# A change to a kernel

A Trainium2 kernel in Tile for eight cores. Each change is traced through the code before it is run; then its result is given, and at the end why.

## The inputs

From the reference program:

~~~python
D_MODEL = 1024
BATCH = 1
SEQ = 256
DEPTH = 2
CHUNK = 64
WINDOW = 128
WIN_CHUNKS = WINDOW // CHUNK
BAND = (WIN_CHUNKS + 1) * CHUNK
HEAD_DIM = 64
ATTN_WIDTH = D_MODEL // 2
N_Q_HEADS = ATTN_WIDTH // HEAD_DIM
N_KV_HEADS = N_Q_HEADS // 4
KV_WIDTH = N_KV_HEADS * HEAD_DIM
LRU_WIDTH = D_MODEL
LRU_BLOCKS = 16
LRU_BLOCK = LRU_WIDTH // LRU_BLOCKS
CONV_WIDTH = 4
LRU_C = 8.0
N_MEM = 256
MEM_HEADS = 4
MEM_WIDTH = D_MODEL // 2
MEM_HEAD_DIM = MEM_WIDTH // MEM_HEADS
N_BRANCH = 3
D_FF = 11 * D_MODEL // 4
EPS = 1e-6
IN_WIDTH = ATTN_WIDTH + 2 * KV_WIDTH + 2 * LRU_WIDTH + MEM_WIDTH + N_BRANCH * D_MODEL
kernel_name = 'hybrid_swa_rglru_memory_macaron'
~~~

The reference program's inputs, by name, type and shape, before any split over the cores:

~~~text
x: bfloat16 [1, 256, 1024]
mem: bfloat16 [1, 256, 1024]
ffn1_norm: bfloat16 [2, 1024]
ffn1_w_gate: bfloat16 [2, 1024, 2816]
ffn1_w_up: bfloat16 [2, 1024, 2816]
ffn1_w_down: bfloat16 [2, 2816, 1024]
mix_norm: bfloat16 [2, 1024]
w_in: bfloat16 [2, 1024, 6400]
gate_bias: bfloat16 [2, 3072]
attn_sinks: bfloat16 [2, 8]
w_attn_out: bfloat16 [2, 512, 1024]
conv_w: bfloat16 [2, 4, 1024]
conv_b: bfloat16 [2, 1024]
lru_wa: bfloat16 [2, 16, 64, 64]
lru_ba: bfloat16 [2, 1024]
lru_wx: bfloat16 [2, 16, 64, 64]
lru_bx: bfloat16 [2, 1024]
lru_lambda: bfloat16 [2, 1024]
w_lru_out: bfloat16 [2, 1024, 1024]
mem_norm: bfloat16 [2, 1024]
w_mem_kv: bfloat16 [2, 1024, 1024]
w_mem_out: bfloat16 [2, 512, 1024]
w_out: bfloat16 [2, 1024, 1024]
ffn2_norm: bfloat16 [2, 1024]
ffn2_w_gate: bfloat16 [2, 1024, 2816]
ffn2_w_up: bfloat16 [2, 1024, 2816]
ffn2_w_down: bfloat16 [2, 2816, 1024]
final_norm: bfloat16 [1024]
~~~

## The kernel

This version passes the check below.

~~~python
import numpy as np
import concourse.bass as bass
from concourse import mybir
BF = mybir.dt.bfloat16
F16 = mybir.dt.float16
F32 = mybir.dt.float32
I32 = mybir.dt.int32
ALU = mybir.AluOpType
ACTF = mybir.ActivationFunctionType
AX = mybir.AxisListType
CORES = ("core_a", "core_b", "hbm")
G8 = [list(range(8))]
DEPTH = 2
EPS = 1e-6
XR, YR, QK, CQ, VV, GG, WIN = 0, 128, 256, 384, 512, 576, 960
def input_shard_spec():
    return {
        "ffn1_w_gate": (None, None, CORES),
        "ffn1_w_up": (None, None, CORES),
        "ffn1_w_down": (None, CORES, None),
        "ffn2_w_gate": (None, None, CORES),
        "ffn2_w_up": (None, None, CORES),
        "ffn2_w_down": (None, CORES, None),
        "mix_norm": (None, CORES),
        "ffn2_norm": (None, CORES),
        "final_norm": (CORES,),
        "attn_sinks": (None, CORES),
        "w_attn_out": (None, None, CORES),
        "conv_w": (None, None, CORES),
        "conv_b": (None, CORES),
        "lru_wa": (None, CORES, None, None),
        "lru_ba": (None, CORES),
        "lru_wx": (None, CORES, None, None),
        "lru_bx": (None, CORES),
        "lru_lambda": (None, CORES),
        "w_lru_out": (None, None, CORES),
        "w_mem_out": (None, None, CORES),
        "w_out": (None, None, CORES),
    }
def _bias_table():
    q = np.arange(256)
    k = np.arange(256)
    dist = np.abs(q[:, None] - k[None, :]).astype(np.float32)
    dc = q[:, None] // 64 - k[None, :] // 64
    ok = (dc >= 0) & (dc <= 2)
    tab = np.zeros((8, 128, 384), np.float32)
    for h in range(8):
        b = np.where(ok, np.float32(2.0 ** (-(h + 1))) * dist, np.float32(1e30))
        tab[h, :, 0:128] = b[0:128, 0:128]
        tab[h, :, 128:384] = b[128:256, :]
    return tab
def kernel(tc, ins, outs):
    nc = tc.nc
    V, S, PE, GP, SY = nc.vector, nc.scalar, nc.tensor, nc.gpsimd, nc.sync
    NB = 2 * (10 * DEPTH)
    pid = nc.sync.partition_id()
    pidg = nc.gpsimd.partition_id()
    bias_tab = nc.inline_tensor(_bias_table(), name="alibi_bias")
    ident_np = nc.inline_tensor(np.eye(128, dtype=np.float32), name="ident_f32")
    from contextlib import ExitStack
    es = ExitStack()
    with es:
        const = es.enter_context(tc.sbuf_pool(name="const", bufs=1))
        wp = es.enter_context(tc.sbuf_pool(name="wp", bufs=1))
        wf = es.enter_context(tc.sbuf_pool(name="wf", bufs=2))
        evp = es.enter_context(tc.sbuf_pool(name="evp", bufs=1))
        wk = es.enter_context(tc.sbuf_pool(name="wk", bufs=2))
        pp = es.enter_context(tc.psum_pool(name="pp", bufs=8))
        def ps(shape, dt=F32):
            return pp.tile(shape, dt, name="ps", tag="ps")
        bufs = {}
        for l in range(DEPTH):
            for t in range(2):
                for nm, shp in (("b1", [128, 8, 128]), ("a1", [128, 8, 128]), ("s1", [128, 8, 2]), ("c", [128, 8, 2, 128]),
                                ("d", [128, 8, 128]), ("e", [128, 8, 128]), ("f", [128, 8, 2]), ("b2", [128, 8, 128]),
                                ("a2", [128, 8, 128]), ("s2", [128, 8, 2])):
                    if l == 0:
                        bufs[nm, l, t] = evp.tile(shp, BF, name=f"rx_{nm}_{t}")
                    else:
                        bufs[nm, l, t] = bufs[nm, 0, t]
        cc = es.enter_context(tc.collective(replica_groups=G8, shared_outs=[b[:] for k, b in bufs.items() if k[1] == 0], sems=NB))
        sem_of = {k: i for i, k in enumerate(bufs)}
        def send(key, src, pattern, alltoall=False):
            dst = bufs[key]
            sem = cc.sems[sem_of[key]]
            kw = {"rearrange": pattern} if alltoall else {"repeat": pattern}
            inc = cc.remote_dma_broadcast_einops(dst[:], src, remote_sem=sem, **kw)
            cc.wait_inc(sem, inc, acquire=[dst[:]])
        chain = []
        DEPTHQ = 3
        SYNC = mybir.DependencyInfo(mybir.DependencyClass.Sync, mybir.DependencyReason.DATA)
        def wload(out, in_):
            i = SY.dma_start(out=out, in_=in_)
            if len(chain) >= DEPTHQ:
                tc.add_manual_dep(i.ins, chain[-DEPTHQ].ins.name, SYNC, reason="pace weight loads")
            chain.append(i)
        def rows(ap):
            return ap.rearrange("(k p) n -> p k n", p=128)
        W = {}
        def load_ffn(n, l):
            for nm in ("gate", "up"):
                src = rows(ins[f"ffn{n}_w_{nm}"][l])
                tl = wf.tile([128, 8, 352], BF, name=f"w{nm}", tag=f"w{nm}")
                for k in (0, 4):
                    wload(tl[:, k:k + 4, :], src[:, k:k + 4, :])
                W[nm, n, l] = tl
            tl = wf.tile([128, 3, 1024], BF, name="wdown", tag="wdown")
            src = ins[f"ffn{n}_w_down"][l]
            wload(tl[:, 0:2, :], src[0:256, :].rearrange("(k p) n -> p k n", p=128))
            wload(tl[0:96, 2, :], src[256:352, :])
            W["down", n, l] = tl
        def load_memkv(l):
            tl = wp.tile([128, 8, 192], BF, name=f"wmkv{l}")
            src = rows(ins["w_mem_kv"][l])
            wload(tl[:, :, 0:128], src[:, :, bass.ds(pid // 2 * 128, 128)])
            wload(tl[:, :, 128:192], src[:, :, bass.ds(pid * 64 + 512, 64)])
            W["mkv", l] = tl
        def load_win(l):
            tl = wp.tile([128, 8, WIN], BF, name=f"win{l}")
            src = rows(ins["w_in"][l])
            hm = pid // 2
            for dst, off, n in ((XR, pid * 128 + 768, 128), (QK, pid * 64, 64),
                                (QK + 64, pid // 4 * 64 + 512, 64), (CQ, hm * 128 + 2816, 128),
                                (YR, pid * 128 + 1792, 128), (VV, pid // 4 * 64 + 640, 64), (GG, pid * 128 + 3328, 128),
                                (GG + 128, pid * 128 + 4352, 128), (GG + 256, pid * 128 + 5376, 128)):
                if dst == GG:
                    load_memkv(l)
                wload(tl[:, :, dst:dst + n], src[:, :, bass.ds(off, n)])
            W["in", l] = tl
        def load_br(l):
            tl = wp.tile([128, 8, 128], BF, name=f"wam{l}")
            wload(tl[0:64], ins["w_attn_out"][l].rearrange("(r p) n -> p r n", p=64))
            wload(tl[64:128], ins["w_mem_out"][l].rearrange("(r p) n -> p r n", p=64))
            W["am", l] = tl
            tl = wp.tile([128, 8, 128], BF, name=f"wlru{l}")
            wload(tl[:], rows(ins["w_lru_out"][l]))
            W["lru", l] = tl
            tl = wp.tile([128, 8, 128], BF, name=f"wout{l}")
            wload(tl[:], rows(ins["w_out"][l]))
            W["out", l] = tl
        x_tok = wp.tile([128, 2, 1024], BF, name="x_tok", tag="k4", bufs=3)
        xin = ins["x"][0].rearrange("(t p) n -> p t n", p=128)
        SY.dma_start(out=x_tok[:, 0, :], in_=xin[:, 0, :])
        SY.dma_start(out=x_tok[:, 1, :], in_=xin[:, 1, :])
        x_own = const.tile([128, 2, 128], BF, name="x_own")
        SY.dma_start(out=x_own[:], in_=xin[:, :, bass.ds(pid * 128, 128)])
        identf = const.tile([128, 128], F32, name="identf")
        S.dma_start(out=identf[:], in_=ident_np[:, :])
        prow0 = const.tile([8, 128], BF, name="prow0")
        S.dma_start(out=prow0[:], in_=ins["ffn1_norm"][0].rearrange("(k p) -> k p", p=128))
        prow = const.tile([128, 128], BF, name="prow")
        V.memset(prow[:], 0.0)
        GP.dma_start(out=prow[8:10, :], in_=ins["mix_norm"][:, :])
        GP.dma_start(out=prow[10:12, :], in_=ins["ffn2_norm"][:, :])
        GP.dma_start(out=prow[12:13, :], in_=ins["ffn1_norm"][1:2, bass.ds(pidg * 128, 128)])
        GP.dma_start(out=prow[13:14, :], in_=ins["final_norm"][:].rearrange("(o p) -> o p", o=1))
        GP.dma_start(out=prow[14:22, :], in_=ins["conv_w"].rearrange("l j c -> (l j) c"))
        GP.dma_start(out=prow[22:24, :], in_=ins["conv_b"][:, :])
        GP.dma_start(out=prow[24:26, :], in_=ins["lru_ba"][:, :])
        GP.dma_start(out=prow[26:28, :], in_=ins["lru_bx"][:, :])
        GP.dma_start(out=prow[28:30, :], in_=ins["lru_lambda"][:, :])
        GP.dma_start(out=prow[30:36, :], in_=ins["gate_bias"].rearrange("l (b c) -> (l b) c", b=3)[:, bass.ds(pidg * 128, 128)])
        GP.dma_start(out=prow[36:52, :], in_=ins["mem_norm"].rearrange("l (k p) -> (l k) p", p=128))
        sink_row = const.tile([1, 2], BF, name="sink_row")
        GP.dma_start(out=sink_row[:], in_=ins["attn_sinks"].rearrange("l o -> o l"))
        abias = const.tile([128, 384], F32, name="abias")
        GP.dma_start(out=abias[:], in_=bias_tab[bass.ds(pidg, 1), :, :].rearrange("o p k -> (o p) k"))
        load_ffn(1, 0)
        mem_tok = wp.tile([128, 2, 1024], BF, name="mem_tok", tag="k4", bufs=3)
        wload(mem_tok[:], ins["mem"][0].rearrange("(t p) n -> p t n", p=128))
        load_win(0)
        load_br(0)
        load_ffn(2, 0)
        load_ffn(1, 1)
        load_win(1)
        load_br(1)
        load_ffn(2, 1)
        blk = {}
        for l in range(DEPTH):
            for nm in ("wa", "wx"):
                tl = const.tile([128, 128], BF, name=f"blk_{nm}{l}")
                V.memset(tl[:], 0.0)
                for j in range(2):
                    GP.dma_start(out=tl[64 * j:64 * j + 64, 64 * j:64 * j + 64], in_=ins[f"lru_{nm}"][l, j])
                blk[nm, l] = tl
        identb = const.tile([128, 128], BF, name="identb")
        V.tensor_copy(identb[:], identf[:])
        identh = const.tile([128, 128], F16, name="identh")
        V.tensor_copy(identh[:], identf[:])
        onesf = const.tile([128, 128], F32, name="onesf")
        V.memset(onesf[:], 1.0)
        onesb = const.tile([128, 1], BF, name="onesb")
        V.memset(onesb[:], 1.0)
        onesrow = const.tile([1, 128], BF, name="onesrow")
        V.memset(onesrow[:], 1.0)
        g_ffn1_0 = const.tile([128, 8], F32, name="g_ffn1_0")
        pt = ps([128, 8], BF)
        PE.transpose(pt[:, :], prow0[:], identb[0:8, 0:8])
        V.tensor_copy(g_ffn1_0[:], pt[:])
        par = const.tile([128, 52], F32, name="par")
        def pcol(i):
            return par[:, i:i + 1]
        nsink = const.tile([128, 2], F32, name="nsink")
        cdec = const.tile([128, 2], F32, name="cdec")
        hbias = const.tile([128, 12], F32, name="hbias")
        convd = {}
        def load_params():
            pt = ps([128, 128], BF)
            PE.transpose(pt[:, :], prow[:], identb[:])
            V.tensor_copy(par[:], pt[:, 0:52])
            V.tensor_scalar(hbias[:], par[:, 24:36], 0.5, None, ALU.mult)
            pt = ps([128, 2])
            PE.matmul(pt[:], onesrow[:], sink_row[:], start=True, stop=True)
            V.tensor_scalar(nsink[:], pt[:], -1.0, None, ALU.mult)
        def load_params2():
            nlam = const.tile([128, 2], F32, name="nlam")
            V.tensor_scalar(nlam[:], par[:, 28:30], -1.0, None, ALU.mult)
            absl = const.tile([128, 2], F32, name="absl")
            V.tensor_tensor(absl[:], par[:, 28:30], nlam[:], ALU.max)
            el = const.tile([128, 2], F32, name="el")
            S.activation(el[:], absl[:], ACTF.Exp, scale=-1.0)
            sp = const.tile([128, 2], F32, name="sp")
            S.activation(sp[:], el[:], ACTF.Ln, bias=1.0)
            V.scalar_tensor_tensor(sp[:], nlam[:], 0.0, sp[:], ALU.max, ALU.add)
            V.tensor_scalar(cdec[:], sp[:], -4.0, None, ALU.mult)
            for l in range(DEPTH):
                for j in range(4):
                    cd = const.tile([128, 128], BF, name=f"convd{l}{j}")
                    V.tensor_scalar(cd[:], identb[:], pcol(14 + 4 * l + j), None, ALU.mult)
                    convd[l, j] = cd
        K1, K2 = 0.703952253, 2.38924456
        RC = 0.5 * K1 ** 3 * 32.0
        def rsqrt(x):
            y = wk.tile([128, 1], I32, name="nr_y0")
            V.tensor_scalar(y[:], x[:].bitcast(I32), -0.5, float(0x5F1FFFF9), ALU.mult, ALU.add)
            y = y[:].bitcast(F32)
            t = wk.tile([128, 1], F32, name="nr_t")
            V.scalar_tensor_tensor(t[:], y, x[:], y, ALU.mult, ALU.mult)
            z = wk.tile([128, 1], F32, name="nr_z")
            V.scalar_tensor_tensor(z[:], t[:], -K2, y, ALU.add, ALU.mult)
            V.scalar_tensor_tensor(t[:], z[:], x[:], z[:], ALU.mult, ALU.mult)
            r = wk.tile([128, 1], F32, name="nr_r", bufs=4)
            V.scalar_tensor_tensor(r[:], t[:], -3.0 / K1 ** 2, z[:], ALU.add, ALU.mult)
            return r
        def tok_sumsq(src):
            junk = wk.tile([128, 1024], BF, name="tn_junk", tag="k2", bufs=4)
            ss = wk.tile([128, 1], F32, name="tn_ss")
            S.activation(junk[:], src, ACTF.Square, accum_out=ss[:])
            return ss
        def tok_norm(src, ss):
            V.tensor_scalar(ss[:], ss[:], 1024 * EPS, None, ALU.add)
            r = rsqrt(ss)
            xn = wk.tile([128, 1024], F16, name="tn_xn", tag="k2", bufs=4)
            V.tensor_scalar(xn[:], src, r[:], RC, ALU.mult, ALU.mult)
            return xn
        xres = [const.tile([128, 128], F32, name=f"xres{t}") for t in range(2)]
        h0 = [wk.tile([128, 8, 128], F16, name=f"h0_{t}", bufs=1) for t in range(2)]
        def prep_x(t, ss):
            xn = tok_norm(x_tok[:, t, :], ss)
            p = ps([128, 8, 128], F16)
            for k in range(8):
                PE.transpose(p[:, k, :], xn[:, 128 * k:128 * k + 128], identh[:])
            for k in range(8):
                if k % 2 == 0:
                    S.activation(h0[t][:, k, :], p[:, k, :], ACTF.Copy, scale=g_ffn1_0[:, k:k + 1])
                else:
                    V.tensor_scalar(h0[t][:, k, :], p[:, k, :], g_ffn1_0[:, k:k + 1], None, ALU.mult)
            p = ps([128, 128], BF)
            PE.transpose(p[:], x_own[:, t, :], identb[:])
            S.copy(xres[t][:], p[:])
        kmem, vmem = {}, {}
        def mem_norm_T():
            ss = [tok_sumsq(mem_tok[:, t, :]) for t in range(2)]
            mT = wp.tile([128, 8, 256], F16, name="memT", tag="k4", bufs=3)
            for t in range(2):
                xn = tok_norm(mem_tok[:, t, :], ss[t])
                p = ps([128, 8, 128], F16)
                for k in range(8):
                    PE.transpose(p[:, k, :], xn[:, 128 * k:128 * k + 128], identh[:])
                S.copy(mT[:, :, 128 * t:128 * t + 128], p[:])
            return mT
        def mem_kv(l, mT):
            w = wp.tile([128, 8, 192], F16, name="wkv")
            for k in range(8):
                V.tensor_scalar(w[:, k, :], W["mkv", l][:, k, :], pcol(36 + 8 * l + k), None, ALU.mult)
            p = ps([128, 256])
            for k in range(8):
                PE.matmul(p[:], w[:, k, 0:128], mT[:, k, :], start=(k == 0), stop=(k == 7))
            kt = const.tile([128, 256], F16, name=f"kmem{l}")
            S.copy(kt[:], p[:])
            p = ps([128, 2, 64])
            for m in range(2):
                for k in range(8):
                    PE.matmul(p[:, m, :], mT[:, k, 128 * m:128 * m + 128], w[:, k, 128:192],
                              start=(k == 0), stop=(k == 7))
            vt = const.tile([128, 2, 64], F16, name=f"vmem{l}")
            S.activation(vt[:], p[:], ACTF.Copy, scale=1.0 / RC)
            kmem[l], vmem[l] = kt, vt
        STAT = {"a1": "s1", "e": "f", "a2": "s2"}
        def stats(key):
            return bufs[(STAT[key[0]],) + key[1:]]
        def norm_dve(key):
            ss = wk.tile([128, 1], F32, name="ss")
            V.tensor_reduce(ss[:], stats(key)[:], AX.XY, ALU.add)
            r = rsqrt(ss)
            dg = wk.tile([128, 128], F32, name="dg")
            V.tensor_scalar(dg[:], identf[:], r[:], RC, ALU.mult, ALU.mult)
            return r, dg
        def norm_bc(dg):
            p = ps([128, 128])
            PE.matmul(p[:], onesf[:], dg[:], start=True, stop=True)
            rb = wk.tile([128, 128], F32, name="rb", bufs=4)
            S.copy(rb[:], p[:])
            return rb
        def x_send(t, key, gcol):
            msg = wk.tile([128, 128], BF, name="msgx")
            V.tensor_scalar(msg[:], xres[t][:], pcol(gcol), None, ALU.mult)
            send(key, msg[:], "R p f -> S p R f")
        def x_stats(t, key):
            sq = wk.tile([128, 128], BF, name="sq")
            S.activation(sq[:], xres[t][:], ACTF.Square)
            p = ps([128, 1])
            PE.matmul(p[:], sq[:], onesb[:], start=True, stop=True)
            hl = wk.tile([128, 2], BF, name="hl")
            V.tensor_scalar(hl[:, 0:1], p[:], 128 * EPS, None, ALU.add)
            V.scalar_tensor_tensor(hl[:, 1:2], p[:], 128 * EPS, hl[:, 0:1], ALU.add, ALU.subtract)
            send((STAT[key[0]],) + key[1:], hl[:], "R p f -> S p R f")
        def ffn(n, l, t, key, okey, gcol):
            wg, wu = W["gate", n, l], W["up", n, l]
            rb = None
            if key is None:
                rhs = lambda k: h0[t][:, k, :]
            else:
                ev = bufs[key]
                rhs = lambda k: ev[:, k, :]
                _, dg = norm_dve(key)
            yield "n"
            hid = wk.tile([128, 3, 128], BF, name="hid")
            pgu = {}
            def mm(m, j):
                mw = 128 if m < 2 else 96
                if j == 0:
                    pgu[m] = ps([128, 2, 128])
                w = (wg, wu)[j]
                for k in range(8):
                    PE.matmul(pgu[m][0:mw, j, :], w[:, k, 128 * m:128 * m + mw], rhs(k), start=(k == 0), stop=(k == 7))
            def acts(ms):
                zs, ths = {}, {}
                for m in ms:
                    mw = 128 if m < 2 else 96
                    if rb is not None:
                        z = wk.tile([128, 128], F32, name="z", bufs=4)
                        V.tensor_tensor(z[0:mw], pgu[m][0:mw, 0, :], rb[0:mw], ALU.mult)
                        zs[m] = z[0:mw]
                    else:
                        zs[m] = pgu[m][0:mw, 0, :]
                for m in ms:
                    mw = 128 if m < 2 else 96
                    ths[m] = wk.tile([128, 128], F32, name="th", bufs=4)
                    S.activation(ths[m][0:mw], zs[m], ACTF.Tanh, scale=0.5)
                for m in ms:
                    mw = 128 if m < 2 else 96
                    V.scalar_tensor_tensor(ths[m][0:mw], ths[m][0:mw], 1.0, zs[m], ALU.add, ALU.mult)
                for m in ms:
                    mw = 128 if m < 2 else 96
                    V.tensor_tensor(hid[0:mw, m, :], ths[m][0:mw], pgu[m][0:mw, 1, :], ALU.mult)
            mm(0, 0)
            mm(0, 1)
            yield "a"
            mm(1, 0)
            yield "g"
            if key is not None:
                rb = norm_bc(dg)
            mm(1, 1)
            yield "u"
            acts((0, 1))
            yield "x"
            mm(2, 0)
            mm(2, 1)
            yield "b"
            acts((2,))
            yield "y"
            wd = W["down", n, l]
            part = wk.tile([128, 8, 128], BF, name="part", tag="k2", bufs=4)
            for ci, (a, b) in enumerate(((0, 3), (3, 6), (6, 8))):
                p = ps([128, b - a, 128])
                for m in range(a, b):
                    for k in range(3):
                        kw = 128 if k < 2 else 96
                        PE.matmul(p[:, m - a, :], wd[0:kw, k, 128 * m:128 * m + 128], hid[0:kw, k, :],
                                  start=(k == 0), stop=(k == 2))
                if ci == 1:
                    V.tensor_copy(part[:, a:b, :], p[:])
                else:
                    S.copy(part[:, a:b, :], p[:])
                if ci == 2:
                    send((f"b{n}", l, t), part[:], "R p S f -> S p R f", alltoall=True)
                yield "DEF"[ci]
            ev = bufs[f"b{n}", l, t]
            p = ps([128, 128])
            for r in range(8):
                PE.matmul(p[:], identb[:], ev[:, r, :], start=(r == 0), stop=(r == 7))
            if rb is None:
                V.scalar_tensor_tensor(xres[t][:], p[:], 0.25, xres[t][:], ALU.mult, ALU.add)
            else:
                d = wk.tile([128, 128], F32, name="dx")
                V.scalar_tensor_tensor(d[:], p[:], 0.25, rb[:], ALU.mult, ALU.mult)
                V.tensor_tensor(xres[t][:], xres[t][:], d[:], ALU.add)
            x_send(t, okey, gcol)
            yield "S"
            x_stats(t, okey)
            yield "X"
        xr_all = [const.tile([128, 260], F16, name=f"xr{l}") for l in range(DEPTH)]
        k_all = [const.tile([64, 256], F16, name=f"kk{l}") for l in range(DEPTH)]
        v_all = [const.tile([128, 2, 64], F16, name=f"vv{l}") for l in range(DEPTH)]
        h_all = [const.tile([128, 256], F32, name=f"hh{l}") for l in range(DEPTH)]
        for l in range(DEPTH):
            V.memset(xr_all[l][:, 0:3], 0.0)
        def exp_rows(src, nk, extra, nm):
            m = wk.tile([128, 1], F32, name=f"m_{nm}")
            V.tensor_reduce(m[:], src, AX.X, ALU.min)
            if extra is not None:
                V.tensor_tensor(m[:], m[:], extra, ALU.min)
            p = wk.tile([128, 256], F16, name=f"p_{nm}")
            den = wk.tile([128, 1], F32, name=f"den_{nm}")
            S.activation(p[:, 0:nk], src, ACTF.Exp, bias=m[:], scale=-1.0, accum_out=den[:])
            es_ = None
            if extra is not None:
                es_ = wk.tile([128, 1], F32, name=f"es_{nm}")
                S.activation(es_[:], extra, ACTF.Exp, bias=m[:], scale=-1.0)
            return p, den, es_
        def inv_diag(den, es_, nm):
            if es_ is not None:
                V.tensor_tensor(den[:], den[:], es_[:], ALU.add)
            V.reciprocal(den[:], den[:])
            dgp = wk.tile([128, 128], F16, name=f"dg_{nm}")
            S.activation(dgp[:], identh[:], ACTF.Copy, scale=den[:])
            return dgp
        def flip(p, dgp, nk, nm, eng):
            pT = ps([128, 2, 128])
            for j in range(nk // 128):
                PE.matmul(pT[:, j, :], p[:, 128 * j:128 * j + 128], dgp[:], start=True, stop=True)
            pS = wk.tile([128, 2, 128], F16, name=f"pS_{nm}")
            if eng == "v":
                V.tensor_copy(pS[:, 0:nk // 128, :], pT[:, 0:nk // 128, :])
            else:
                S.copy(pS[:, 0:nk // 128, :], pT[:, 0:nk // 128, :])
            return pS
        def mixer(l, t):
            ev = bufs["a1", l, t]
            w = W["in", l]
            ts = slice(128 * t, 128 * t + 128)
            r, dg = norm_dve(("a1", l, t))
            yield "n"
            def proj(out, c):
                for k in range(8):
                    PE.matmul(out, w[:, k, c:c + 128], ev[:, k, :], start=(k == 0), stop=(k == 7))
            pA = ps([128, 2, 128])
            proj(pA[:, 0, :], XR)
            pB = ps([128, 320])
            proj(pB[:, 0:128], QK)
            yield "p"
            proj(pB[:, 128:256], CQ)
            rb = norm_bc(dg)
            yield "q"
            xr = xr_all[l]
            V.tensor_tensor(xr[:, 3 + 128 * t:131 + 128 * t], pA[:, 0, :], rb[:], ALU.mult)
            q = wk.tile([64, 128], F16, name="q")
            V.tensor_tensor(q[:], pB[0:64, 0:128], rb[0:64], ALU.mult)
            V.tensor_tensor(k_all[l][:, ts], pB[64:128, 0:128], rb[64:128], ALU.mult)
            cq = wk.tile([128, 128], F16, name="cq")
            V.scalar_tensor_tensor(cq[:], pB[:, 128:256], -128.0 ** -0.5, rb[:], ALU.mult, ALU.mult)
            proj(pA[:, 1, :], YR)
            for k in range(8):
                PE.matmul(pB[:, 256:320], ev[:, k, :], w[:, k, VV:VV + 64], start=(k == 0), stop=(k == 7))
            S.activation(v_all[l][:, t, :], pB[:, 256:320], ACTF.Copy, scale=r[:])
            yield "r"
            pC = ps([128, 128])
            b0 = 128 * t
            for j in range(4):
                PE.matmul(pC[:], convd[l, j][:], xr[:, b0 + j:b0 + j + 128], start=(j == 0), stop=(j == 3))
            xc = wk.tile([128, 128], F16, name="xc")
            S.activation(xc[:], pC[:], ACTF.Identity, bias=pcol(22 + l))
            nk = 128 * (t + 1)
            pS_ = ps([128, 512])
            PE.matmul(pS_[:, 0:nk], q[:], k_all[l][:, 0:nk], start=True, stop=True)
            pM = ps([128, 256])
            PE.matmul(pM[:], cq[:], kmem[l][:], start=True, stop=True)
            sc = wk.tile([128, 256], F32, name="sc")
            ab = abias[:, 0:128] if t == 0 else abias[:, 128:384]
            V.scalar_tensor_tensor(sc[:, 0:nk], pS_[:, 0:nk], -0.125, ab, ALU.mult, ALU.add)
            yield "c"
            pG = ps([128, 3, 128])
            proj(pG[:, 0, :], GG)
            pR = ps([128, 2, 128])
            PE.matmul(pR[:, 0, :], blk["wa", l][:], xc[:], start=True, stop=True)
            PE.matmul(pR[:, 1, :], blk["wx", l][:], xc[:], start=True, stop=True)
            tr = wk.tile([128, 128], F32, name="tr")
            S.activation(tr[:], pR[:, 0, :], ACTF.Tanh, bias=hbias[:, l:l + 1], scale=0.5)
            a = wk.tile([128, 128], F32, name="a_l")
            S.activation(a[:], tr[:], ACTF.Exp, bias=cdec[:, l:l + 1], scale=cdec[:, l:l + 1])
            x1 = wk.tile([128, 128], F32, name="x1")
            S.activation(x1[:], a[:], ACTF.Square)
            S.activation(x1[:], x1[:], ACTF.Relu, bias=1.0, scale=-1.0)
            tg = wk.tile([128, 128], F32, name="tg")
            S.activation(tg[:], pR[:, 1, :], ACTF.Tanh, bias=hbias[:, 2 + l:3 + l], scale=0.5)
            yield "G"
            pa, dena, esa = exp_rows(sc[:, 0:nk], nk, nsink[:, l:l + 1], "a")
            pm, denm, _ = exp_rows(pM[:], 256, None, "m")
            proj(pG[:, 1, :], GG + 128)
            yield "e"
            proj(pG[:, 2, :], GG + 256)
            yi = wk.tile([128, 128], I32, name="sq_y")
            s1 = wk.tile([128, 128], F32, name="sq_t")
            s2 = wk.tile([128, 128], F32, name="sq_z")
            u = wk.tile([128, 128], F32, name="u_l")
            yr = wk.tile([128, 128], F32, name="yr")
            y2 = wk.tile([128, 128], F32, name="y2")
            V.tensor_scalar(yi[:], x1[:].bitcast(I32), -0.5, float(0x5F1FFFF9), ALU.mult, ALU.add)
            y0 = yi[:].bitcast(F32)
            V.tensor_tensor(s1[:], y0, y0, ALU.mult)
            V.tensor_tensor(yr[:], pA[:, 1, :], rb[:], ALU.mult)
            S.activation(y2[:], yr[:], ACTF.Square, scale=0.044715 ** 0.5)
            V.tensor_tensor(s1[:], s1[:], x1[:], ALU.mult)
            dga = inv_diag(dena, esa, "a")
            V.scalar_tensor_tensor(s2[:], s1[:], -K2, y0, ALU.add, ALU.mult)
            V.scalar_tensor_tensor(u[:], tg[:], 1.0, xc[:], ALU.add, ALU.mult)
            V.tensor_tensor(s1[:], s2[:], s2[:], ALU.mult)
            dgm = inv_diag(denm, None, "m")
            V.tensor_tensor(s1[:], s1[:], x1[:], ALU.mult)
            V.scalar_tensor_tensor(x1[:], u[:], 0.5 * K1 ** 3, x1[:], ALU.mult, ALU.mult)
            V.scalar_tensor_tensor(s1[:], s1[:], -3.0 / K1 ** 2, s2[:], ALU.add, ALU.mult)
            V.tensor_tensor(x1[:], x1[:], s1[:], ALU.mult)
            V.scalar_tensor_tensor(y2[:], y2[:], 1.0, yr[:], ALU.add, ALU.mult)
            S.activation(y2[:], y2[:], ACTF.Tanh, scale=0.7978845608028654)
            if t == 0:
                V.tensor_copy(x1[:, 0:1], u[:, 0:1])
            hh = h_all[l]
            init = 0.0 if t == 0 else hh[:, 127:128]
            V.tensor_tensor_scan(hh[:, ts], a[:], x1[:], init, ALU.mult, ALU.add)
            V.scalar_tensor_tensor(y2[:], y2[:], 1.0, yr[:], ALU.add, ALU.mult)
            msg = wk.tile([128, 2, 128], BF, name="msgc")
            V.scalar_tensor_tensor(msg[:, 1, :], hh[:, ts], 0.25, y2[:], ALU.mult, ALU.mult)
            yield "N"
            pST = flip(pa, dga, nk, "a", "s")
            pSM = flip(pm, dgm, 256, "m", "s")
            yield "f"
            pO = ps([128, 128])
            for j in range(t + 1):
                PE.matmul(pO[0:64, :], v_all[l][:, j, :], pST[:, j, :], start=(j == 0), stop=(j == t))
            for j in range(2):
                PE.matmul(pO[64:128, :], vmem[l][:, j, :], pSM[:, j, :], start=(j == 0), stop=(j == 1))
            S.activation(msg[:, 0, :], pO[:], ACTF.Copy, scale=RC)
            send(("c", l, t), msg[:], "R p j f -> S p R j f")
            yield "o"
            gz = wk.tile([128, 3, 128], F32, name="gz", bufs=1)
            V.tensor_tensor(gz[:], pG[:], rb[:].unsqueeze(1).to_broadcast([128, 3, 128]), ALU.mult)
            gt = wk.tile([128, 3, 128], F32, name="gt")
            for j in range(3):
                c = 6 + 3 * l + j
                S.activation(gt[:, j, :], gz[:, j, :], ACTF.Tanh, bias=hbias[:, c:c + 1], scale=0.5)
            yield "t"
            ev = bufs["c", l, t]
            p = ps([128, 2, 128])
            pm = ps([128, 128])
            for rr in range(8):
                PE.matmul(p[:, 0, :], W["am", l][0:64, rr, :], ev[0:64, rr, 0, :], start=(rr == 0), stop=(rr == 7))
                PE.matmul(pm[:], W["am", l][64:128, rr, :], ev[64:128, rr, 0, :], start=(rr == 0), stop=(rr == 7))
            m3 = wk.tile([128, 3, 128], F32, name="m3")
            pl = ps([128, 128])
            for rr in range(8):
                PE.matmul(pl[:], W["lru", l][:, rr, :], ev[:, rr, 1, :], start=(rr == 0), stop=(rr == 7))
            V.scalar_tensor_tensor(m3[:, 0, :], gt[:, 0, :], 1.0, p[:, 0, :], ALU.add, ALU.mult)
            V.scalar_tensor_tensor(m3[:, 2, :], gt[:, 2, :], 1.0, pm[:], ALU.add, ALU.mult)
            V.tensor_tensor(m3[:, 0, :], m3[:, 0, :], m3[:, 2, :], ALU.add)
            V.scalar_tensor_tensor(m3[:, 1, :], gt[:, 1, :], 1.0, pl[:], ALU.add, ALU.mult)
            msg = wk.tile([128, 128], BF, name="msgd")
            V.tensor_tensor(msg[:], m3[:, 0, :], m3[:, 1, :], ALU.add)
            send(("d", l, t), msg[:], "R p f -> S p R f")
            yield "B"
            ev = bufs["d", l, t]
            p = ps([128, 128])
            for rr in range(8):
                PE.matmul(p[:], W["out", l][:, rr, :], ev[:, rr, :], start=(rr == 0), stop=(rr == 7))
            V.scalar_tensor_tensor(xres[t][:], p[:], 0.5, xres[t][:], ALU.mult, ALU.add)
            x_send(t, ("e", l, t), 10 + l)
            yield "W"
            x_stats(t, ("e", l, t))
            yield "X"
        def final(t):
            ev = bufs["a2", DEPTH - 1, t]
            ss = wk.tile([128, 1], F32, name="ss")
            V.tensor_reduce(ss[:], stats(("a2", DEPTH - 1, t))[:], AX.XY, ALU.add)
            r = rsqrt(ss)
            rt = wk.tile([128, 1], F32, name="rt")
            V.tensor_scalar(rt[:], r[:], RC, None, ALU.mult)
            p = ps([128, 8, 128], BF)
            for k in range(8):
                PE.transpose(p[:, k, :], ev[:, k, :], identb[:])
            o = wk.tile([128, 8, 128], BF, name="osb", tag="k2", bufs=4)
            V.tensor_scalar(o[:, 0:4, :], p[:, 0:4, :], rt[:], None, ALU.mult)
            S.activation(o[:, 4:8, :], p[:, 4:8, :], ACTF.Copy, scale=rt[:])
            SY.dma_start(out=outs[0][0, 128 * t:128 * t + 128, :], in_=o[:].rearrange("p k f -> p (k f)"))
            yield "Z"
        def half(t):
            for l in range(DEPTH):
                yield from ffn(1, l, t, None if l == 0 else ("a2", l - 1, t), ("a1", l, t), 8 + l)
                yield from mixer(l, t)
                yield from ffn(2, l, t, ("e", l, t), ("a2", l, t), 12 if l == 0 else 13)
            yield from final(t)
        T2 = range(2)
        s0, s1_ = tok_sumsq(x_tok[:, 0, :]), tok_sumsq(x_tok[:, 1, :])
        prep_x(0, s0)
        prep_x(1, s1_)
        halves = [half(t) for t in T2]
        def steps(order):
            for c in order.split():
                got = next(halves[int(c[0])])
                assert got == c[1], (got, c)
        es.enter_context(tc.manual_schedule(engines={
            mybir.EngineType.PE, mybir.EngineType.DVE, mybir.EngineType.Activation, mybir.EngineType.Pool}))
        ffn_order = "0n 0a 0g 0u 1X 0x 0b 0y 1n 1a 1g 0D 0E 0F 1u 1x 1b 0S 1y 1D 0X 1E 1F"
        mix_order = "1S 0n 0p 0q 1X 0r 0c 0G 1n 0e 0N 1p 1q 0f 1r 0o 1c 1G 0t 1e 1N 0B 1f 1o 1t 0W 1B 0X"
        steps("0n 0a 0g 0u 0x 0b 0y 1n 1a 1g 0D 0E 0F")
        load_params()
        steps("1u 1x 1b 1y")
        load_params2()
        steps("1D 1E 1F")
        mT = mem_norm_T()
        mem_kv(0, mT)
        for l in range(DEPTH):
            if l > 0:
                steps("1S " + ffn_order)
            steps(("0S 0X " if l == 0 else "") + mix_order)
            if l == 0:
                mem_kv(1, mT)
            steps("1W " + ffn_order)
        steps("0Z 1S 1X 1Z")
~~~

## The check

Each version is built for the chip and then run in the instruction-level simulator with its race detector on. The run must end, and the outputs must be finite and agree with the reference within bounds. A version can fail by a data race, a semaphore race, a deadlock, NaN or inf, wrong values, a read of memory that it has not written, or a refusal by the build. The simulator fills memory that was never written with NaN and refuses most reads of bytes that still belong to an earlier tile. Tile gives a tile its slot at its first write; tiles of one tag take their slots in the order in which the code first writes them, while other ready work may be reordered; a deadlock over slots is found when the kernel is built.

## Change 1, to the kernel above

~~~diff
--- before.py
+++ after.py
@@ -202,13 +202,14 @@
             return par[:, i:i + 1]
         nsink = const.tile([128, 2], F32, name="nsink")
         cdec = const.tile([128, 2], F32, name="cdec")
-        hbias = const.tile([128, 12], F32, name="hbias")
+        hbias = const.tile([128, 14], F32, name="hbias")
         convd = {}
         def load_params():
             pt = ps([128, 128], BF)
             PE.transpose(pt[:, :], prow[:], identb[:])
             V.tensor_copy(par[:], pt[:, 0:52])
-            V.tensor_scalar(hbias[:], par[:, 24:36], 0.5, None, ALU.mult)
+            V.tensor_scalar(hbias[:, 0:12], par[:, 24:36], 0.5, None, ALU.mult)
+            V.tensor_scalar(hbias[:, 12:14], par[:, 10:12], 0.5, None, ALU.mult)
             pt = ps([128, 2])
             PE.matmul(pt[:], onesrow[:], sink_row[:], start=True, stop=True)
             V.tensor_scalar(nsink[:], pt[:], -1.0, None, ALU.mult)
@@ -296,6 +297,11 @@
             vt = const.tile([128, 2, 64], F16, name=f"vmem{l}")
             S.activation(vt[:], p[:], ACTF.Copy, scale=1.0 / RC)
             kmem[l], vmem[l] = kt, vt
+        FILL = []
+        def fill(n=1):
+            while n and FILL:
+                FILL.pop(0)()
+                n -= 1
         STAT = {"a1": "s1", "e": "f", "a2": "s2"}
         def stats(key):
             return bufs[(STAT[key[0]],) + key[1:]]
@@ -312,13 +318,19 @@
             rb = wk.tile([128, 128], F32, name="rb", bufs=4)
             S.copy(rb[:], p[:])
             return rb
-        def x_send(t, key, gcol):
+        def x_gain(t, gcol):
+            xg = wk.tile([128, 128], F32, name="xg")
+            S.activation(xg[:], xres[t][:], ACTF.Copy, scale=pcol(gcol))
+            return xg
+        def x_send(t, key, gain, d, xg):
             msg = wk.tile([128, 128], BF, name="msgx")
-            V.tensor_scalar(msg[:], xres[t][:], pcol(gcol), None, ALU.mult)
+            V.scalar_tensor_tensor(msg[:], d, gain, xg[:], ALU.mult, ALU.add)
             send(key, msg[:], "R p f -> S p R f")
-        def x_stats(t, key):
+        def x_square(t):
             sq = wk.tile([128, 128], BF, name="sq")
             S.activation(sq[:], xres[t][:], ACTF.Square)
+            return sq
+        def x_stats(t, key, sq):
             p = ps([128, 1])
             PE.matmul(p[:], sq[:], onesb[:], start=True, stop=True)
             hl = wk.tile([128, 2], BF, name="hl")
@@ -389,26 +401,30 @@
                         kw = 128 if k < 2 else 96
                         PE.matmul(p[:, m - a, :], wd[0:kw, k, 128 * m:128 * m + 128], hid[0:kw, k, :],
                                   start=(k == 0), stop=(k == 2))
-                if ci == 1:
-                    V.tensor_copy(part[:, a:b, :], p[:])
-                else:
-                    S.copy(part[:, a:b, :], p[:])
+                S.copy(part[:, a:b, :], p[:])
                 if ci == 2:
                     send((f"b{n}", l, t), part[:], "R p S f -> S p R f", alltoall=True)
+                if ci == 2:
+                    xg = x_gain(t, gcol)
                 yield "DEF"[ci]
+            if rb is None:
+                gq = wk.tile([128, 1], F32, name="gq")
+                V.tensor_scalar(gq[:], pcol(gcol), 0.25, None, ALU.mult)
             ev = bufs[f"b{n}", l, t]
             p = ps([128, 128])
             for r in range(8):
                 PE.matmul(p[:], identb[:], ev[:, r, :], start=(r == 0), stop=(r == 7))
             if rb is None:
+                x_send(t, okey, gq[:], p[:], xg)
                 V.scalar_tensor_tensor(xres[t][:], p[:], 0.25, xres[t][:], ALU.mult, ALU.add)
             else:
                 d = wk.tile([128, 128], F32, name="dx")
                 V.scalar_tensor_tensor(d[:], p[:], 0.25, rb[:], ALU.mult, ALU.mult)
+                x_send(t, okey, pcol(gcol), d[:], xg)
                 V.tensor_tensor(xres[t][:], xres[t][:], d[:], ALU.add)
-            x_send(t, okey, gcol)
+            sq = x_square(t)
             yield "S"
-            x_stats(t, okey)
+            x_stats(t, okey, sq)
             yield "X"
         xr_all = [const.tile([128, 260], F16, name=f"xr{l}") for l in range(DEPTH)]
         k_all = [const.tile([64, 256], F16, name=f"kk{l}") for l in range(DEPTH)]
@@ -464,17 +480,19 @@
             rb = norm_bc(dg)
             yield "q"
             xr = xr_all[l]
-            V.tensor_tensor(xr[:, 3 + 128 * t:131 + 128 * t], pA[:, 0, :], rb[:], ALU.mult)
             q = wk.tile([64, 128], F16, name="q")
-            V.tensor_tensor(q[:], pB[0:64, 0:128], rb[0:64], ALU.mult)
-            V.tensor_tensor(k_all[l][:, ts], pB[64:128, 0:128], rb[64:128], ALU.mult)
             cq = wk.tile([128, 128], F16, name="cq")
-            V.scalar_tensor_tensor(cq[:], pB[:, 128:256], -128.0 ** -0.5, rb[:], ALU.mult, ALU.mult)
+            FILL.extend([
+                lambda: V.tensor_tensor(xr[:, 3 + 128 * t:131 + 128 * t], pA[:, 0, :], rb[:], ALU.mult),
+                lambda: V.tensor_tensor(q[:], pB[0:64, 0:128], rb[0:64], ALU.mult),
+                lambda: V.tensor_tensor(k_all[l][:, ts], pB[64:128, 0:128], rb[64:128], ALU.mult),
+                lambda: V.scalar_tensor_tensor(cq[:], pB[:, 128:256], -128.0 ** -0.5, rb[:], ALU.mult, ALU.mult)])
             proj(pA[:, 1, :], YR)
             for k in range(8):
                 PE.matmul(pB[:, 256:320], ev[:, k, :], w[:, k, VV:VV + 64], start=(k == 0), stop=(k == 7))
             S.activation(v_all[l][:, t, :], pB[:, 256:320], ACTF.Copy, scale=r[:])
             yield "r"
+            fill(9)
             pC = ps([128, 128])
             b0 = 128 * t
             for j in range(4):
@@ -517,28 +535,35 @@
             yr = wk.tile([128, 128], F32, name="yr")
             y2 = wk.tile([128, 128], F32, name="y2")
             V.tensor_scalar(yi[:], x1[:].bitcast(I32), -0.5, float(0x5F1FFFF9), ALU.mult, ALU.add)
+            fill()
             y0 = yi[:].bitcast(F32)
             V.tensor_tensor(s1[:], y0, y0, ALU.mult)
             V.tensor_tensor(yr[:], pA[:, 1, :], rb[:], ALU.mult)
             S.activation(y2[:], yr[:], ACTF.Square, scale=0.044715 ** 0.5)
+            GP.tensor_tensor(y2[:], y2[:], yr[:], ALU.mult)
+            GP.tensor_tensor(y2[:], y2[:], yr[:], ALU.add)
+            S.activation(y2[:], y2[:], ACTF.Tanh, scale=0.7978845608028654)
             V.tensor_tensor(s1[:], s1[:], x1[:], ALU.mult)
+            fill()
             dga = inv_diag(dena, esa, "a")
             V.scalar_tensor_tensor(s2[:], s1[:], -K2, y0, ALU.add, ALU.mult)
-            V.scalar_tensor_tensor(u[:], tg[:], 1.0, xc[:], ALU.add, ALU.mult)
+            fill()
             V.tensor_tensor(s1[:], s2[:], s2[:], ALU.mult)
             dgm = inv_diag(denm, None, "m")
+            V.scalar_tensor_tensor(u[:], tg[:], 1.0, xc[:], ALU.add, ALU.mult)
             V.tensor_tensor(s1[:], s1[:], x1[:], ALU.mult)
             V.scalar_tensor_tensor(x1[:], u[:], 0.5 * K1 ** 3, x1[:], ALU.mult, ALU.mult)
             V.scalar_tensor_tensor(s1[:], s1[:], -3.0 / K1 ** 2, s2[:], ALU.add, ALU.mult)
+            fill()
             V.tensor_tensor(x1[:], x1[:], s1[:], ALU.mult)
-            V.scalar_tensor_tensor(y2[:], y2[:], 1.0, yr[:], ALU.add, ALU.mult)
-            S.activation(y2[:], y2[:], ACTF.Tanh, scale=0.7978845608028654)
+            fill()
             if t == 0:
                 V.tensor_copy(x1[:, 0:1], u[:, 0:1])
             hh = h_all[l]
             init = 0.0 if t == 0 else hh[:, 127:128]
             V.tensor_tensor_scan(hh[:, ts], a[:], x1[:], init, ALU.mult, ALU.add)
             V.scalar_tensor_tensor(y2[:], y2[:], 1.0, yr[:], ALU.add, ALU.mult)
+            fill(9)
             msg = wk.tile([128, 2, 128], BF, name="msgc")
             V.scalar_tensor_tensor(msg[:, 1, :], hh[:, ts], 0.25, y2[:], ALU.mult, ALU.mult)
             yield "N"
@@ -570,22 +595,26 @@
             pl = ps([128, 128])
             for rr in range(8):
                 PE.matmul(pl[:], W["lru", l][:, rr, :], ev[:, rr, 1, :], start=(rr == 0), stop=(rr == 7))
-            V.scalar_tensor_tensor(m3[:, 0, :], gt[:, 0, :], 1.0, p[:, 0, :], ALU.add, ALU.mult)
-            V.scalar_tensor_tensor(m3[:, 2, :], gt[:, 2, :], 1.0, pm[:], ALU.add, ALU.mult)
-            V.tensor_tensor(m3[:, 0, :], m3[:, 0, :], m3[:, 2, :], ALU.add)
-            V.scalar_tensor_tensor(m3[:, 1, :], gt[:, 1, :], 1.0, pl[:], ALU.add, ALU.mult)
             msg = wk.tile([128, 128], BF, name="msgd")
-            V.tensor_tensor(msg[:], m3[:, 0, :], m3[:, 1, :], ALU.add)
-            send(("d", l, t), msg[:], "R p f -> S p R f")
+            FILL.extend([
+                lambda: V.scalar_tensor_tensor(m3[:, 0, :], gt[:, 0, :], 1.0, p[:, 0, :], ALU.add, ALU.mult),
+                lambda: V.scalar_tensor_tensor(m3[:, 2, :], gt[:, 2, :], 1.0, pm[:], ALU.add, ALU.mult),
+                lambda: V.tensor_tensor(m3[:, 0, :], m3[:, 0, :], m3[:, 2, :], ALU.add),
+                lambda: V.scalar_tensor_tensor(m3[:, 1, :], gt[:, 1, :], 1.0, pl[:], ALU.add, ALU.mult),
+                lambda: (V.tensor_tensor(msg[:], m3[:, 0, :], m3[:, 1, :], ALU.add),
+                         send(("d", l, t), msg[:], "R p f -> S p R f"))])
+            xg = x_gain(t, 10 + l)
             yield "B"
+            fill(9)
             ev = bufs["d", l, t]
-            p = ps([128, 128])
+            pw = ps([128, 128])
             for rr in range(8):
-                PE.matmul(p[:], W["out", l][:, rr, :], ev[:, rr, :], start=(rr == 0), stop=(rr == 7))
-            V.scalar_tensor_tensor(xres[t][:], p[:], 0.5, xres[t][:], ALU.mult, ALU.add)
-            x_send(t, ("e", l, t), 10 + l)
+                PE.matmul(pw[:], W["out", l][:, rr, :], ev[:, rr, :], start=(rr == 0), stop=(rr == 7))
+            x_send(t, ("e", l, t), hbias[:, 12 + l:13 + l], pw[:], xg)
+            V.scalar_tensor_tensor(xres[t][:], pw[:], 0.5, xres[t][:], ALU.mult, ALU.add)
+            sq = x_square(t)
             yield "W"
-            x_stats(t, ("e", l, t))
+            x_stats(t, ("e", l, t), sq)
             yield "X"
         def final(t):
             ev = bufs["a2", DEPTH - 1, t]
@@ -612,17 +641,25 @@
         s0, s1_ = tok_sumsq(x_tok[:, 0, :]), tok_sumsq(x_tok[:, 1, :])
         prep_x(0, s0)
         prep_x(1, s1_)
+        warm = const.tile([128, 256], BF, name="warm")
+        V.memset(warm[:], 0.0)
         halves = [half(t) for t in T2]
         def steps(order):
             for c in order.split():
+                if c[0] == "w":
+                    p = ps([128, 256])
+                    for _ in range(int(c[1:])):
+                        PE.matmul(p[:], identb[:], warm[:], start=True, stop=True)
+                    continue
                 got = next(halves[int(c[0])])
                 assert got == c[1], (got, c)
         es.enter_context(tc.manual_schedule(engines={
             mybir.EngineType.PE, mybir.EngineType.DVE, mybir.EngineType.Activation, mybir.EngineType.Pool}))
-        ffn_order = "0n 0a 0g 0u 1X 0x 0b 0y 1n 1a 1g 0D 0E 0F 1u 1x 1b 0S 1y 1D 0X 1E 1F"
-        mix_order = "1S 0n 0p 0q 1X 0r 0c 0G 1n 0e 0N 1p 1q 0f 1r 0o 1c 1G 0t 1e 1N 0B 1f 1o 1t 0W 1B 0X"
-        steps("0n 0a 0g 0u 0x 0b 0y 1n 1a 1g 0D 0E 0F")
+        ffn_order = "0n 0a 1X 0g 0u 0x 0b 0y 1n 1a 1g 0D 0E 0F 1u 1x 1b 0S 1y w6 0X 1D 1E 1F w8"
+        mix_order = "1S 0n 0p 1X 0q 0r 0c 0G 1n 0e 1p 1q 1r 0N 0f 1c 0o 1G 0t 1e 0B 1N 1f 0W 1o 1t 0X 1B"
+        steps("0n 0a 0g 0u 0x 0b 0y 1n 1a 1g 0D 0E")
         load_params()
+        steps("0F")
         steps("1u 1x 1b 1y")
         load_params2()
         steps("1D 1E 1F")
~~~

### Trace

1. Diff in order.
 - `hbias` grows from 12 to 14 columns; columns 12:14 come from `par[:, 10:12]`.
 - A `FILL` list and `fill` are added: closures run later.
 - `x_gain` writes new tag `xg` ([128,128] F32, 2 slots) on Activation. `x_send` becomes `d*gain + xg`. `x_stats` is split, with `x_square` writing `sq`.
 - `ffn`: the second `part` copy moves to Activation, `xg` is made in step F, new tag `gq` appears, and the send precedes the `xres` update.
 - `mixer`: four Vector ops are deferred from step r; the gelu polynomial moves to GpSimd; `u` moves down; five merge ops including `send(("d", l, t))` are deferred from step B; `pw` replaces `p` in W.
 - `warm` (BF16, 512 bytes) and `wN` steps write a `ps` tile nobody reads. The step orders change, and `load_params` runs before `0F`.

2. Parameters. Are the new `hbias` columns right? `prow[10:12]` holds `ffn2_norm`, so `par[:, 10:12]` is the gain of layers 0 and 1, and `hbias[:, 12 + l]` is half of it. Old message: `(xres + 0.5*pw) * g`. New: `pw*(0.5*g) + xres*g`, which is equal. The widest older index is `6 + 3*1 + 2 = 11`, so nothing overlaps. In `ffn`, without `rb`: `p*(0.25*g) + xres*g`; with `rb`: `d*g + xres*g`, where `d` already holds 0.25 and `rb`. Both agree.

3. Is `par` written before the first `x_gain`? The first steps stop at `0E`, then comes `load_params()`, then `steps("0F")`. In F, `ci == 2` calls `x_gain(t, gcol)`, after `V.tensor_copy(par[:], pt[:, 0:52])`. It closes there.

4. Is `xg` stale by its use? Half 0 writes it at 0F and reads it at 0S; no `xres[0]` update lies between. In the mixer, B writes it and W reads it; again only W updates `xres`. The new `x_gain` stands before the `xres` update, so the increment is not counted twice. Slots: 0F and 1F give two live, 0S frees one, 1S the other; then 0B/0W and 1B/1W. Never three. `sq` is written at S or W and read at X: with `1S 0n 0p 1X` and `0W 1o 1t 0X`, two suffice.

5. Step names. Mixer half 0 in the new order: n p q r c G e N f o t B W X, as yielded. Half 1: S, X, n p q r c G e N f o t B, then `1W` outside and `1X` in `ffn_order`. FFN half 0: n a g u x b y D E F S X; half 1: X, n a g u x b y D E F. `w6` and `w8` are caught by `c[0] == "w"` before indexing `halves`. The asserts hold, and the end `0Z 1S 1X 1Z` fits.

6. First deferral. Step 0r puts four closures in `FILL`; the next step 0c starts with `fill(9)`, so `xr`, `q`, `k_all`, `cq` of half 0 are written before the conv and score matmuls. Half 1 queues at 1r; the next step, 0N, has five single `fill()` calls and a `fill(9)`, so all four run there, before 1c reads. Do the closures see rebound names? `xr`, `pA`, `pB`, `rb`, `q`, `cq`, `ts`, `l`, `t` belong to one generator call each and none is rebound before use.

 Half 1 writes `xr` columns 131..258; half 0's conv read columns 0..130. These are disjoint.

7. Delayed reads of `pA` and `pB`. `proj(pA[:, 1, :], YR)` now runs before `pA[:, 0, :]` is read. Its start clears bits in the bank; the Trainium skill's PSUM page says `first_mm` clears bits and not data. The XR group is already complete and nothing adds to it, so its values survive. The same holds for QK and CQ in `pB`. The Activation read of `pB[:, 256:320]` and the Vector reads share a bank; Tile's bank tracker serializes any two engines within a tile.

8. Second deferral. 0B queues five closures; 1N runs one at each of its five `fill()` calls: `m3[0]`, `m3[2]`, their sum, `m3[1]`, then `msg` plus the send. The order satisfies every read. 0W follows 1N and 1f and begins with `fill(9)`, already empty. 1B queues five; after `mem_kv(1, mT)` or directly, 1W begins with `fill(9)` and runs them before its matmuls on `d`. Names: `p` would have been rebound in W, but that tile is now `pw`; `pm` is rebound to PSUM before the closures exist; `msg` is `msgd` by then. All bound rightly.

9. PSUM slots (8), with engines in traced order: can a first write wait for a later release?
 - 0p: `pA0 pB0` = 2; 1X and the 0q norm each reach 3 transiently.
 - 0c: the fill ends `pB0`; then `pA0 pS_ pM0` = 3.
 - 0G: `pA0 pM0 pG0 pR0` = 4; 0e leaves `pA0 pG0`.
 - 1p: 4; 1q: 5 transiently; 0N ends `pA0` and `pB1`, leaving `pG0 pA1`.
 - 1c: 4 at most; 0o: 4; 1G: `pG0 pA1 pM1 pG1 pR1` = 5; 0t ends `pG0`; 1e ends `pM1`.
 - 0B: `pA1 pG1 p pm pl` = 5; 1N ends all but `pG1`.
 - 1B: 3, and `mem_kv` adds one at a time, since each copy frees its tile.
 - FFN: about 3, plus one for `w6` or `w8`, whose tile ends with its last matmul.
 The peak is far below 8, and each release stands earlier in the trace than the write that needs it.

10. Other slots. `rb` (4): at most the two mixer ones or two FFN ones, plus a neighbour ending at S. `gt` of half 0 lives from 0t to 1N; half 1's is written at 1t, after. `m3`, `msgd`, `q`, `cq`, `sc`, `p_a`: two at most. `gz` has one slot; 0t's reads precede 1t's write. Added SBUF is about 1.6 KiB (`xg` 1024 bytes, `warm` 512, trifles), so no sum is due.

11. GpSimd ops. `y2 = c*yr^2` on Activation, then `y2*yr`, then `+ yr`: equal to the old `(y2 + 1)*yr`. All operands are F32 in SBUF, so the PSUM ban does not apply. The skill's GPSIMD page warns that consecutive Pool instructions are no barrier where a different core's partitions are read; here partitions match, and Tile orders tracked reads. The Tanh follows on Activation, and the final `(y2 + 1)*yr` on Vector comes later in the trace. `yr` is written by Vector before all its readers.

12. Reordered Vector chain. `u` is written before `x1 = u*...*x1` and before `V.tensor_copy(x1[:, 0:1], u[:, 0:1])`. `s2`, `s1` keep their order. `x_send` takes at most one PSUM tensor (`p` or `pw`) and `xg` from SBUF, which is legal.

13. Remote buffers reused by layer 1. Can a peer overwrite `d` early? Its layer-1 `d` needs this core's `e`, whose `msgx` reads `pw`, the product of all eight `d` reads. `a1` is last read by `pG`, which feeds `gt` and so `d`, now through the closures, still data-dependent. Likewise `c` is read before `d` leaves, and `b` before `a` leaves. Each key has its own semaphore and a single send per core, so counts are unchanged. All cores trace one order, and every wait follows its own send in it, so no cycle appears.

14. `warm` is memset before any `w` step; the matmul is BF16 with 256 columns, 1 KiB of one bank, started and stopped each time. Nothing reads it.

15. Weighing: no fault was found. The riskiest new access is the deferred read of `p`, `pm`, `pl` for `d`; `fill(9)` at the head of W closes it, with the rename to `pw`. The forecast is a pass; what remains is unseen builder behaviour around the GpSimd ops and the unread warm tile.

Verdict before the run: it passes the check (chance of passing: 90 in 100).

### Result

The version passed the check.

## Why change 1 passed

A near version read memory that it had not written, or went out of bounds:

~~~text
concourse.bass_interp.WorkerFailure: Worker process crashed during simulation: 1 (exit code 1), 2 (exit code 1), 3 (exit code 1), 4 (exit code 1), 5 (exit code 1), 6 (exit code 1), 7 (exit code 1), 8 (exit code 1)
Worker 1 raised RuntimeError: Attempt to read data for sbuf tensor par_273 (id: 66) accessed memory that's uninitialized
(The other workers' errors are in this exception's `raised`, and on stderr.)
~~~

From that version to this one:

~~~diff
--- before.py
+++ after.py
@@ -393,5 +393,4 @@
             acts((2,))
             yield "y"
-            xg = x_gain(t, gcol)
             wd = W["down", n, l]
             part = wk.tile([128, 8, 128], BF, name="part", tag="k2", bufs=4)
@@ -406,4 +405,6 @@
                 if ci == 2:
                     send((f"b{n}", l, t), part[:], "R p S f -> S p R f", alltoall=True)
+                if ci == 2:
+                    xg = x_gain(t, gcol)
                 yield "DEF"[ci]
             if rb is None:
@@ -657,6 +658,7 @@
         ffn_order = "0n 0a 1X 0g 0u 0x 0b 0y 1n 1a 1g 0D 0E 0F 1u 1x 1b 0S 1y w6 0X 1D 1E 1F w8"
         mix_order = "1S 0n 0p 1X 0q 0r 0c 0G 1n 0e 1p 1q 1r 0N 0f 1c 0o 1G 0t 1e 0B 1N 1f 0W 1o 1t 0X 1B"
-        steps("0n 0a 0g 0u 0x 0b 0y 1n 1a 1g 0D 0E 0F")
+        steps("0n 0a 0g 0u 0x 0b 0y 1n 1a 1g 0D 0E")
         load_params()
+        steps("0F")
         steps("1u 1x 1b 1y")
         load_params2()
~~~

The place most easily broken is the first read of `par`. `x_gain` reads `pcol(gcol)`, a column of `par`, whose only writer is `V.tensor_copy(par[:], pt[:, 0:52])` inside `load_params()`. The rule comes from the code and the message: Tile keeps the traced order of a read and a write of the same bytes of a tile, and the simulator refused this read of bytes that no earlier instruction had written.

In the near version `xg = x_gain(t, gcol)` stood right after `yield "y"`, so it was traced in step `0D`, and `steps("0n 0a 0g 0u 0x 0b 0y 1n 1a 1g 0D 0E 0F")` ran whole before `load_params()`. The read therefore preceded the write; the message names `par_273` as uninitialized.

Here two edits act together: `x_gain` moves under `if ci == 2:`, into step F, and the first list ends at `0E`, followed by `load_params()` and only then `steps("0F")`. The half-0 read comes after the write, and half 1's at `1F` later still.

The deferred closures hold as well: `fill(9)` after `yield "r"`, the fills before step N's yield, and `fill(9)` after `yield "B"` empty `FILL` before the consumers, and `pw` keeps `p` bound to the merge tile.

On a chip. No chip run of this version is shown, and a pass in the simulator leaves that open.

The trace in hindsight. The forecast was right. Step 3 decided it: it names the writer of `par`, the split at `0E` and the read in F, which is exactly what the near version lacked.

Step 9 recounts correctly in traced order. `gz` reads `pG` in step t, and `0o` and `1G` precede `0t`, so "`pG0 pA1 pM1 pG1 pR1` = 5; 0t ends `pG0`" is right; "0N ends `pA0` and `pB1`, leaving `pG0 pA1`" and "1q: 5 transiently" are right too. "0c: ... `pA0 pS_ pM0` = 3" does not list `pC`, but the count stands: `pC` is written after the fill has ended `pB0`, and `xc` reads it before `pS_` is written. The peak is 5 of 8.

The pass settles step 15's doubt on the GpSimd operations and the unread warm tile for the checker only.

To carry over. When a parameter read is added to an early step of a manually scheduled kernel, find the trace position of that parameter's only write and compare it with the first step that reads it, including the prologue's step list.
